# A change to a kernel

A Trainium2 kernel in Tile. Each change is traced through the code before it is run; then its result is given, and at the end why.

## The inputs

From the reference program:

~~~python
D_MODEL = 1024
BATCH = 1
SEQ = 256
DEPTH = 1
N_META = 16
HEAD_DIM = 64
ATTN_HEADS = (D_MODEL // 2) // HEAD_DIM
KV_HEADS = 2
GQA_GROUP = ATTN_HEADS // KV_HEADS
ATTN_WIDTH = ATTN_HEADS * HEAD_DIM
KV_WIDTH = KV_HEADS * HEAD_DIM
LRU_WIDTH = D_MODEL // 2
LRU_BLOCKS = 8
LRU_BLOCK = LRU_WIDTH // LRU_BLOCKS
LRU_C = 8.0
CONV_WIDTH = 4
WINDOW = 128
BLOCK = 128
PAD = BLOCK - N_META
MIX_WIDTH = ATTN_WIDTH + LRU_WIDTH
IN_WIDTH = ATTN_WIDTH + 2 * KV_WIDTH + 2 * LRU_WIDTH
D_FF = 4 * D_MODEL
EPS = 1e-6
NEG = -1e30
HEAD_DIM_2 = 128
N_HEADS_MOBA = 8
N_HEADS_GDN = 8
MOBA_WIDTH = N_HEADS_MOBA * HEAD_DIM_2
GDN_WIDTH = N_HEADS_GDN * HEAD_DIM_2
MOBA_BLOCK = 256
MOBA_TOPK = 3
MOBA_Q_CHUNK = 32
GDN_CHUNK = 64
ROPE_THETA = 10000.0
D_FF_2 = -(-8 * D_MODEL // (3 * 256)) * 256
PLE_DIM = 256
IN_SIZES = (MOBA_WIDTH, MOBA_WIDTH, MOBA_WIDTH, 3 * GDN_WIDTH, GDN_WIDTH,
            N_HEADS_GDN, N_HEADS_GDN, D_MODEL, D_MODEL)
IN_WIDTH_2 = int(sum(IN_SIZES))
def setup_inputs(seed=0):
    out = dict(first_inputs(seed))
    for name, value in second_inputs(seed + 1).items():
        if name != "x":
            out[name + "_2"] = value
    return out
def setup_inputs(seed=0):
    import zlib
    import numpy as np
    out = dict(_drawn_inputs(seed))
    spreads = {}
    factors = {'b_a': 30.738, 'b_x': 8.0, 'attn_sinks': 8.0}
    for name, (base, spread) in spreads.items():
        noise = np.random.default_rng([zlib.crc32(name.encode()), seed]).standard_normal(out[name].shape)
        drawn = base * np.exp(spread * noise) if base else spread * noise
        out[name] = __import__('jax').numpy.asarray(drawn.astype(out[name].dtype))
    for name, factor in factors.items():
        out[name] = (out[name] * factor).astype(out[name].dtype)
    return out
~~~

## The kernel

This version passes the check below. Parts that the changes do not touch are left out, as marked.

~~~python
from contextlib import ExitStack
import numpy as np
import concourse.bass as bass
from concourse import mybir
from concourse._compat import with_exitstack
F32 = mybir.dt.float32
F32R = mybir.dt.float32r
BF16 = mybir.dt.bfloat16
AF = mybir.ActivationFunctionType
ALU = mybir.AluOpType
AX = mybir.AxisListType
PSUM = bass.MemoryType.PSUM
P = 128
D = 1024
KD = D // P
T = 256
NM = 16
GW = 544
TM = T + NM
EPS = 1e-6
NEG = -1e30
NW, NR, NG, TAIL = 9, 3, 38, 5
HOP, AHEAD, SLACK, LEAD, URGENT = 0.2, 1.2, 0.0, 1.4, 2
ADD, SUB, MUL, MAX = ALU.add, ALU.subtract, ALU.mult, ALU.max
CST = {}
_off = 0
for _n, _w in (("mask_a", 144), ("mask_b", 256), ("mask_c", 256), ("mle", 128), ("mgt", 128),
               ("lvl", 3 * 128), ("nsl", 128), ("bd", 128), ("eye", 16), ("tri", 128), ("cos", 256), ("sin", 256)):
    CST[_n] = (_off, _w)
    _off += _w
NCST = _off
VEC = {}
_off = 0
for _n, _w in (("conv_w", 16), ("conv_b", 4), ("b_a", 4), ("b_x", 4), ("lam", 4), ("conv2", 96), ("gdn", 1)):
    VEC[_n] = (_off, _w)
    _off += _w
NVEC = _off
ROWS = {"g_pre_mix": 0, "g_post_mix": 1, "g_pre_ffn": 2, "g_post_ffn": 3, "ln_pre_mix": 4,
        "ln_post_mix": 5, "ln_pre_ffn": 6, "ln_post_ffn": 7, "ln_ple": 8}
WARM, KEEP = 8, (1, 1)
FIRST = "x0 x1 x2 x3 k0 k1 q0 q1 y0 y1"
MIXED = "01234567"
ORDER = "0 1 ga 2 3 pa z gb"
SAME = dict(act=0.1, dve=0.12, pool=0.1, pe=0.0, dma=0.0)
class Clock:
    def __init__(self):
        self.now = dict.fromkeys(("act", "dve", "pool", "pe", "dma"), 0.0)
        self.done, self.read, self.by = {}, {}, {}
        self.bank, self.user = {}, {}
    def of(self, *tiles):
        return max((self.done.get(t.tensor.name, 0.0) for t in tiles), default=0.0)
    def step(self, eng, cost, outs, ins):
        t = self.now[eng]
        for n in ins:
            t = max(t, self.done.get(n, 0.0) + (HOP if self.by.get(n) != eng else SAME[eng]))
            if n in self.bank:
                t = max(t, self.bank[n] if self.user.get(n) != eng else 0.0)
        for n in outs:
            if n in self.bank:
                t = max(t, self.read.get(n, 0.0), self.done.get(n, 0.0) if self.by.get(n) != eng else 0.0)
        end = t + cost
        self.now[eng] = end - 2.0 if eng == "dma" else end
        for n in ins:
            self.read[n] = max(self.read.get(n, 0.0), end)
            if n in self.bank:
                self.bank[n], self.user[n] = end, eng
        for n in outs:
            self.done[n], self.by[n] = end, eng
class Soon(tuple):
    pass
class Timed:
    def __init__(self, clock, eng, name):
        self.clock, self.eng, self.name = clock, eng, name
    def __getattr__(self, op):
        call = getattr(self.eng, op)
        def f(*args, **kw):
            r = call(*args, **kw)
            aps = [(k, x) for k, x in list(enumerate(args)) + list(kw.items()) if hasattr(x, "tensor")]
            outs = [x.tensor.name for k, x in aps if k in (0, "out", "accum_out")]
            ins = [x.tensor.name for k, x in aps if k not in (0, "out", "accum_out")]
            o = args[0] if args else kw["out"]
            n = o.free_size()
            if "dma" in op:
                self.clock.step("dma", 2.0 + 3.1e-6 * n * o.partition_size() * 4, outs, ins)
                return r
            if self.name == "pe":
                if op == "transpose":
                    cost = 0.11
                elif kw["rhs"].dtype == F32R:
                    cost = max(0.104, 0.422e-3 * n)
                else:
                    cost = max(0.207, 1.69e-3 * n)
            elif self.name == "act":
                cost = 0.06 + 0.833e-3 * n + (0.093 if "accum_out" in kw else 0.0)
            elif self.name == "dve":
                m = max(x.free_size() for k, x in aps)
                cost = 0.07 + 1.04e-3 * m + (0.06 if op == "scalar_tensor_tensor" else 0.0)
            else:
                cost = 0.46 if kw.get("op") == ALU.pow else 0.09 + 2.1e-3 * n
            self.clock.step(self.name, cost, outs, ins)
            return r
        return f
@with_exitstack
def griffin_then_moba_gdn_kernel(ctx: ExitStack, tc, a, out):
    nc = tc.nc
    clk = Clock()
    act, dve, pool, pe, dma = (Timed(clk, e, n) for e, n in (
        (nc.scalar, "act"), (nc.vector, "dve"), (nc.gpsimd, "pool"), (nc.tensor, "pe"), (nc.sync, "dma")))
    cp = ctx.enter_context(tc.tile_pool(name="cp", bufs=1))
    wp = ctx.enter_context(tc.tile_pool(name="wp", bufs=NW))
    hp = ctx.enter_context(tc.tile_pool(name="hp", bufs=1))
    pp = ctx.enter_context(tc.tile_pool(name="pp", bufs=8, space=PSUM))
    dp = ctx.enter_context(tc.tile_pool(name="dp", bufs=1, space=bass.MemoryType.DRAM))
    ctx.enter_context(tc.manual_schedule())
    def pt():
        t = pp.tile([P, 512], F32, tag="ps", name="ps")
        clk.bank[t.tensor.name] = 0.0
        return t
    def gt(n=512, dt=F32, nm="g"):
        return hp.tile([P, GW], dt, tag="g", name=nm, bufs=NG)[:, :n]
    def gr(nm="gr"):
        return [gt(dt=F32R, nm=nm) for _ in range(2)]
    def small(nm, shape, bufs=1):
        return hp.tile(list(shape), F32, tag=nm, name=nm, bufs=bufs)
    def a3(ap, n):
        return ap.rearrange("p (a b) -> p a b", a=n)
    def bc4(ap, n=4):
        return ap.unsqueeze(1).to_broadcast([P, n, ap.shape[1]])
    def bcr(ap, n, w=P):
        return ap.unsqueeze(2).to_broadcast([P, n, w])
    def blk(j):
        return slice(j * P, (j + 1) * P)
    def sub(tiles, k):
        if k // 2 >= len(tiles) or tiles[k // 2] is None:
            return None
        return [x[:, (k % 2) * T:(k % 2 + 1) * T] for x in tiles[k // 2]]
    def mm(o, l, r, start=True, stop=True):
        pe.matmul(o, lhsT=l, rhs=r, start=start, stop=stop)
    def mm3(o, l, r, start, stop):
        mm(o, l[0], r[0], start, False)
        mm(o, l[0], r[1], False, False)
        mm(o, l[1], r[0], False, stop)
    def hilo(src, hi, lo, eng=None):
        act.activation(hi, src, AF.Copy)
        (eng or dve).tensor_tensor(lo, src, hi.bitcast(F32), op=SUB)
    def tr4(src):
        ps = pt()
        for j in range(4):
            pe.transpose(ps[:, blk(j)], src[:, blk(j)], ident)
        return ps
    ident = cp.tile([P, P], F32, name="ident")
    cst = cp.tile([P, NCST], F32, name="cst")
    vec = cp.tile([P, NVEC], F32, name="vec")
    bcv = cp.tile([P, 24], F32, name="bcv")
    mhalf = cp.tile([P, 8], F32, name="mhalf")
    ones = cp.tile([P, 1], F32, name="ones")
    def C(n, i=0, w=None):
        o, full = CST[n]
        return cst[:, o + i:o + i + (full if w is None else w)]
    def V(n, i, w=1):
        o, _ = VEC[n]
        return vec[:, o + i:o + i + w]
    jobs, posts, sides = [], [], []
    END = object()
    pos = dict(dma=0, prep=0, base=0, use=0, free=0)
    flat, raws, wts, half, extras, lows = [], {}, {}, [], {}, []
    def job(srcs, fn):
        jobs.append((srcs, fn))
    def weight_dma():
        i = pos["dma"]
        if i < len(flat):
            raws[i] = wp.tile([P, D], F32, tag="raw", name="raw", bufs=NR)
            clk.now["dma"] = max([clk.now["dma"]] + lows[i - NR:i - NR + 1] * (i >= NR))
            dma.dma_start(raws[i], flat[i])
            pos["dma"] += 1
            if i in extras:
                extras[i]()
    def low_eng(i, j):
        return pool if (i, j) in ((0, 0), (1, 0), (1, 1)) else dve
    def prep():
        i = pos["prep"]
        if not half:
            assert i < pos["free"] + NW
            while pos["dma"] <= i:
                weight_dma()
            half[:] = [wp.tile([P, D], F32R, tag=n, name=n) for n in ("whi", "wlo")]
            hilo(*[x[:, 0:512] for x in [raws[i]] + half], low_eng(i, 0))
            return
        hilo(*[x[:, 512:D] for x in [raws.pop(i)] + half], low_eng(i, 1))
        lows.append(clk.of(half[1]))
        wts[i] = tuple(half)
        half.clear()
        pos["prep"] += 1
        while pos["dma"] < min(len(flat), pos["prep"] + NR):
            weight_dma()
    def arrival():
        return clk.of(raws[pos["prep"]]) if pos["prep"] in raws else 1e9
    def prefetch():
        while pos["prep"] < min(len(flat), pos["free"] + NW) and (
                pos["prep"] < pos["use"] + URGENT or
                max(clk.now["act"], clk.now["dve"], arrival()) < clk.now["pe"] + AHEAD):
            prep()
    def weight(j):
        i = pos["base"] + j
        pos["use"] = max(pos["use"], i + 1)
        while pos["prep"] <= i:
            prep()
        return wts[i]
    def free(j):
        pos["free"] = pos["base"] + j
        for i in [i for i in wts if i < pos["free"]]:
            del wts[i]
    def advance(s):
        y = next(s[1], END)
        if y is END:
            sides.remove(s)
        else:
            s[0] = () if y is None else y if isinstance(y, (tuple, list)) else (y,)
        return y is not END and y is not None
    def side(g, first=False):
        s = [(), g]
        sides.insert(0 if first else len(sides), s)
        advance(s)
    def tick(weights=True):
        for fn in posts[:]:
            posts.remove(fn)
            fn()
        for s in sides[:]:
            while s in sides and clk.of(*s[0]) + HOP <= clk.now["pe"] + (LEAD if isinstance(s[0], Soon) else SLACK):
                if not advance(s):
                    break
        if weights:
            prefetch()
    def idle():
        for fn in posts[:]:
            posts.remove(fn)
            fn()
        ts = [clk.of(*s[0]) + HOP for s in sides]
        if ts:
            i = ts.index(min(ts))
            clk.now["pe"] = max(clk.now["pe"], ts[i])
            advance(sides[i])
        prefetch()
    def run():
        for srcs, _ in jobs:
            flat.extend(srcs)
        for srcs, fn in jobs:
            if pos["base"]:
                tick()
            fn()
            free(len(srcs))
            pos["base"] += len(srcs)
        while posts or sides:
            idle()
    def kview(w, n):
        return [[x[:, i * (D // n):(i + 1) * (D // n)] for i in range(n)] for x in w]
    def gain(n, scale=None, eng=dma):
        t = [gt(nm="gain") for _ in range(2)]
        for j in range(2):
            eng.dma_start(t[j], a["rows"][ROWS[n], j * 512:(j + 1) * 512].partition_broadcast(P))
            if scale is not None:
                pool.tensor_scalar(t[j], t[j], scale, None, op0=MUL)
        return t
    def pow_mhalf(dst, ss, scale, eps, eng):
        r, c = ss.shape
        ms = small("ms", (P, 8), 8)
        eng.tensor_scalar(ms[:r, :c], ss, scale, eps, op0=MUL, op1=ADD)
        pool.tensor_tensor(dst, ms[:r, :c], mhalf[:r, :c], op=ALU.pow)
    def sq_half(ss, j, src):
        r = src.shape[0]
        junk = hp.tile([P, 512], BF16, tag="junk", name="junk", bufs=2)
        act.activation(junk[:r], src, AF.Square, scale=1.0 / 32, accum_out=ss[:r, j:j + 1])
    def rstd(ss, r, eps):
        ms = small("ms", (P, 8), 8)
        dve.scalar_tensor_tensor(ms[:r, 0:1], in0=ss[:r, 0:1], scalar=eps, in1=ss[:r, 1:2], op0=ADD, op1=ADD)
        pool.tensor_tensor(ms[:r, 1:2], ms[:r, 0:1], mhalf[:r, 0:1], op=ALU.pow)
        return ms[:r, 1:2]
    def norm_of(hv, eps=EPS):
        ss = small("ss", (P, 2), 8)
        for j in range(2):
            sq_half(ss, j, hv[j])
        return rstd(ss, hv[0].shape[0], eps)
    def now(g):
        for _ in g:
            pass
    def u_T(us, dst, col):
        r = us[0].shape[0]
        for j in range(2):
            yield us[j]
            ps = a3(pt(), 4)
            for k in range(4):
                pe.transpose(ps[:, k, :r], us[j][:, blk(k)], ident[:r, :r])
            hilo(ps[:, :, :r], dst[0][:, 4 * j:4 * j + 4, col:col + r], dst[1][:, 4 * j:4 * j + 4, col:col + r])
    def uT_tiles():
        return [hp.tile([P, KD, TM], F32R, tag=f"uT{i}", name=f"uT{i}") for i in range(2)]
    def ucol(u, c0, n):
        return lambda k: [x[:, k, c0:c0 + n] for x in u]
    def ws_pair(src, rhs, post):
        st = {}
        def fn(m):
            if m == 0:
                st["ps"] = pt()
            w = kview(weight(0), KD)
            for k in range(KD):
                mm3(st["ps"][:, m * T:(m + 1) * T], [x[k] for x in w], when(lambda: rhs(k)), k == 0, k == KD - 1)
                if k % 2:
                    tick()
            if m == 1:
                posts.append(lambda: post(st["ps"]))
        for m in range(2):
            job([src[m]], lambda m=m: fn(m))
    def ws_one(src, rhs, n, post):
        def fn():
            ps = pt()
            w = kview(weight(0), KD)
            for k in range(KD):
                mm3(ps[:, :n], [x[k] for x in w], rhs()(k), k == 0, k == KD - 1)
                if k % 2:
                    tick()
            posts.append(lambda: post(ps))
        job([src], fn)
    def tok_mm(ps, t, kk, w, u, cols=slice(0, 512)):
        w = kview(w, 2)
        for k in range(2):
            mm3(ps[t][:, 0:cols.stop - cols.start], [x[:, 2 * kk + k, blk(t)] for x in u], [x[k][:, cols] for x in w],
                kk == 0 and k == 0, kk == 3 and k == 1)
            tick()
    def tok_group(src, u, post):
        st = {}
        def fn(kk):
            if kk == 0:
                st["ps"] = [pt(), pt()]
            for t in range(2):
                tok_mm(st["ps"], t, kk, weight(0), u())
                if kk == 3:
                    posts.append(lambda t=t: post(st["ps"], t))
        for kk in range(4):
            job([src[kk]], lambda kk=kk: fn(kk))
    def tok_split(groups, after=None, cut=()):
# ... lines 340 to 342 left out
            def part(g, t, ks):
                u = U.get("next") or U["u"]
                for kk in ks:
                    c = 0
                    for x, n in zip(ps[g][t], widths[g]):
                        cols = slice(c, c + n)
                        tok_mm({t: x}, t, kk, weight(4 * g + kk), u, cols)
                        if kk == 3:
                            posts.append(lambda x=x, cols=cols: groups[g][1]({t: x}, t, *([cols] if cut else [])))
                        c += n
# ... lines 353 to 368 left out
    def when(u):
        while u() is None:
            idle()
        return u()
    def ko1(acc, w, u, j, t, first, last):
        mm3(acc[t][j], [x[:, blk(t)] for x in u], [x[j] for x in w], first, last)
    def ko(acc, src, u, first):
        def fn():
            if first:
                acc[:] = [[pt(), pt()] for t in range(2)]
            w = kview(weight(0), 2)
            for t in range(2):
                for j in range(2):
                    ko1(acc, w, when(u), j, t, first, False)
                    tick()
        job([src], fn)
# ... lines 385 to 401 left out
    def chain_norm(g1, hv, eps, g2, dst, raw_T=False):
# ... lines 403 to 431 left out
        return chain
    def softplus(dst, src, n):
        e = small("sp_e", (P, 16))[:, :n]
        act.activation(e, src, AF.Abs)
        act.activation(e, e, AF.Exp, scale=-1.0)
# ... lines 437 to 447 left out
        pool.tensor_scalar(s, src, 0.0, None, op0=MAX)
        pool.tensor_tensor(dst, s, p, op=ADD)
    def softmax4(parts, scale, sink, norm):
        mx = small("s_m", (P, 4), 4)
        sm = small("s_r", (P, 8), 4)
        for i, (s, src, mask, red) in enumerate(parts):
# ... lines 454 to 473 left out
    hh = [hp.tile([P, D], F32, name=f"h{t}") for t in range(2)]
    h = [[x[:, 0:512], x[:, 512:1024]] for x in hh]
    e_d = dp.tile([P, 2048], F32, name="e_d")
    praw = gt()
    wab = [gt() for i in range(2)]
    U = {}
    G = {}
    xmt = wp.tile([P, D], F32, tag="whi", name="xmt")
# ... lines 482 to 484 left out
    xg = wp.tile([P, D], F32, tag="wlo", name="xg")
# ... lines 486 to 495 left out
    def lru_consts():
        dve.tensor_scalar(hb, V("b_a", 0, 8), 0.5, None, op0=MUL)
        dve.tensor_scalar(nl, V("lam", 0, 4), -1.0, None, op0=MUL)
        softplus(spl, nl, 4)
        pool.tensor_scalar(c4[:, 0:4], spl, -4.0, None, op0=MUL)
        pool.tensor_scalar(c4[:, 4:8], spl, 4.0, None, op0=MUL)
    def x_dma():
        dma.dma_start(hh[1], a["x"][P:T, :])
    def vec_dma():
        dma.dma_start(vec, a["vec"])
    def attn_dma():
        dma.dma_start(bcv, a["bc"].partition_broadcast(P))
        dma.dma_start(cst[:, :400], a["cst"][:, :400])
    def cst_dma():
        dma.dma_start(cst[:, 400:], a["cst"][:, 400:])
    extras.update({0: x_dma, 1: vec_dma, 3: lambda: dma.dma_start(wab[0], a["wab"][0]), 4: lambda: dma.dma_start(wab[1], a["wab"][1]),
                   7: attn_dma, 20: cst_dma})
    def start():
# ... lines 514 to 518 left out
        for _ in range(WARM):
            mm(gps[0][:, 0:P], warm, warm)
        for j in range(2):
            mm(gps[j], warm, xg[:, j * 512:(j + 1) * 512])
        def keep(n):
            for _ in range(n):
                mm(accs[1][1][:, 0:P], warm, warm)
        def square(hv):
            ss = small("ss", (P, 2), 8)
            for j in range(2):
                sq_half(ss, j, hv[j])
            return ss
        def scaled(hv, rs, j0=0):
            r = hv[0].shape[0]
            us = [gt(nm="u")[:r] for x in hv]
            for j, x in enumerate(hv):
                dve.scalar_tensor_tensor(us[j], in0=x, scalar=rs, in1=gps[j0 + j][:r], op0=MUL, op1=MUL)
            return us
        def ple(c, j, ts=(0, 1)):
            w = kview(wts.get(pos["base"] + c) or half, 2)
            for t in ts:
                ko1(accs, w, [x[:, c * T:(c + 1) * T] for x in pT], j, t, c == 0, c == 1)
        ss0 = square(h[0])
        rs0 = rstd(ss0, P, EPS)
        pT = gr()
        hilo(praw, *pT)
        ssm = square(xm)
        us0 = scaled(h[0], rs0)
# ... lines 547 to 553 left out
        keep(KEEP[1])
        now(t0)
        ss1 = square(h[1])
        usm = scaled(xm[:1], rsm)
# ... lines 558 to 563 left out
        us1 = scaled(h[1], rs1)
        now(u_T(usm, u, 0))
        now(u_T(us1, u, NM + P))
        ple(1, 0)
        prep()
        prep()
        ple(1, 1)
        def spill():
            lru_consts()
            for t in range(2):
                for j in range(2):
                    yield
                    ev = gt(nm="ev")
                    act.activation(ev, accs[t][j], AF.Copy)
                    k = 2 * t + j
                    dma.dma_start(e_d[:, k * 512:(k + 1) * 512], ev)
        side(spill())
    job([a["wple"][0], a["wple"][1]], start)
    w1 = a["w1in"]
    S1 = dict(q=[], kv=[], mix=[None] * 4, lru=[], conv=[])
    def uc(c0, n):
        return lambda k: [x[:, k, c0:c0 + n] for x in U["u"]]
    def kv_post(c, ps):
        t = gt(TM)
        act.activation(t, ps[:, :TM], AF.Copy)
        S1["kv"].append(t)
        if c == 1:
            side(v_tok(t))
    def v_tok(vT):
        yield vT
        ps = pt()
        pe.transpose(ps[:NM, 0:P], vT[:, 0:NM], ident)
        for t in range(2):
            pe.transpose(ps[:, blk(1 + t)], vT[:, NM + t * P:NM + (t + 1) * P], ident)
        vtok = S1["vtok"] = a3(gt(3 * P), 3)
        dve.tensor_copy(vtok[:NM, 0, :], ps[:NM, 0:P])
        dve.tensor_copy(vtok[:, 1:3, :], a3(ps[:, P:3 * P], 2))
    def attn(j):
        qt, kT = S1["q"][j], S1["kv"][0]
        yield qt, kT
        pss = [pt(), pt()]
        for t in range(2):
            for b in range(2):
                r = slice(64 * b, 64 * b + 64)
                c, c0 = (slice(0, 144), 0) if t == 0 else (slice(144, 400), NM)
                mm(pss[b][:, c], qt[r, blk(t)], kT[r, c0:c0 + c.stop - c.start])
        sink = bcv[:, j:j + 5:4].unsqueeze(2).to_broadcast([P, 2, 2])
        s = [gt(400), gt(400)]
# ... lines 612 to 617 left out
        for b in range(2):
# ... lines 619 to 621 left out
            for kt in range(2):
                pe.transpose(ps[1][:, blk(2 * b + kt)], p1[:, blk(kt)], ident)
        act.activation(pT_[0][:, 0:T], ps[0][:, 0:T], AF.Copy)
        act.activation(pT_[0][:NM, T:], ps[0][:NM, T:], AF.Copy)
        act.activation(pT_[1], ps[1], AF.Copy)
        while "vtok" not in S1:
            yield
        vtok = S1["vtok"]
        yield [vtok] + pT_
        po = pt()
        for b in range(2):
            r = slice(64 * b, 64 * b + 64)
            def pv(i, k, n=P):
                return pT_[i][:n, blk(k)]
            mm(po[r, 0:P], vtok[:NM, 0, r], pv(0, 2 + b, NM), True, False)
            mm(po[r, 0:P], vtok[:, 1, r], pv(0, b), False, True)
            mm(po[r, P:T], vtok[:, 1, r], pv(1, 2 * b), True, False)
            mm(po[r, P:T], vtok[:, 2, r], pv(1, 2 * b + 1), False, True)
        if S1["mix"][j // 2] is None:
            S1["mix"][j // 2] = gr("mixT")
        hilo(po[:, :T], *sub(S1["mix"], j))
    def q_post(c, ps):
        x = gt()
        act.activation(x, ps, AF.Copy)
        S1["q"] += [x[:, 0:T], x[:, T:2 * T]]
        for m in range(2):
            side(attn(2 * c + m))
    def xr_post(j, ps):
        c, m = divmod(j, 2)
        if m == 0:
            S1["lru"].append(dict(xc=gt(GW), at=gt(GW), m2=gt(GW), th=[gt(GW), gt(GW)]))
        L = S1["lru"][c]
        cols = slice(m * TM, (m + 1) * TM)
        x = L["xc"][:, cols]
        act.activation(x, ps[:, :TM], AF.Identity, scale=V("conv_w", 12 + j), bias=V("conv_b", j))
        for s in (1, 2, 3):
            dve.scalar_tensor_tensor(x[:, s:], in0=ps[:, :TM - s], scalar=V("conv_w", 4 * (3 - s) + j),
                                     in1=x[:, s:], op0=MUL, op1=ADD)
        side(lru_gates(L, j, cols))
    def lru_gates(L, j, cols):
        yield L["xc"]
        pg = []
        for i in range(2):
            pg.append(pt())
            mm(pg[i][:, :TM], wab[i][:, blk(j)], L["xc"][:, cols])
        for i in range(2):
            act.activation(L["th"][i][:, cols], pg[i][:, :TM], AF.Tanh, scale=0.5, bias=hb[:, 4 * i + j:4 * i + j + 1])
        act.activation(L["at"][:, cols], L["th"][0][:, cols], AF.Exp, scale=c4[:, j:j + 1], bias=c4[:, j:j + 1])
        act.activation(L["th"][0][:, cols], L["th"][0][:, cols], AF.Tanh, scale=c4[:, 4 + j:5 + j],
                       bias=c4[:, 4 + j:5 + j])
        if j % 2 == 0:
            return
# ... lines 674 to 678 left out
        if j == 1:
            return
        yield [X["m2"] for X in S1["lru"]]
        for X in S1["lru"]:
            act.activation(X["m2"], X["m2"], AF.Sqrt, scale=0.0625)
        yield [X["m2"] for X in S1["lru"]]
        for X in S1["lru"]:
            pool.tensor_tensor(X["xc"], X["xc"], X["m2"], op=MUL)
            for m in range(2):
# ... lines 688 to 690 left out
    def yr_post(c, ps):
        y, y2 = gt(), gt()
        act.activation(y, ps, AF.Copy)
        act.activation(y2, ps, AF.Square)
        side(rec(c, y, y2))
    def rec(c, y, y2):
        yield y2
        dve.tensor_scalar(y2, y2, 0.044715, 1.0, op0=MUL, op1=ADD)
        pool.tensor_tensor(y2, y2, y, op=MUL)
        yield y2
        act.activation(y2, y2, AF.Tanh, scale=float(np.sqrt(2.0 / np.pi)))
        yield y2
        dve.scalar_tensor_tensor(y, in0=y2, scalar=1.0, in1=y, op0=ADD, op1=MUL)
        while "done" not in S1["lru"][c]:
            yield
        yield S1["lru"][c]["m2"]
        pool.tensor_tensor(a3(y, 2), a3(y, 2), a3(S1["lru"][c]["m2"], 2)[:, :, NM:], op=MUL)
        yield y
        t = gr("mixT")
        hilo(y, *t)
        S1["mix"][2 + c] = t
    for part in FIRST.split():
        c = int(part[1])
        if part[0] == "x":
            ws_one(w1[c], lambda: uc(0, TM), TM, lambda ps, c=c: xr_post(c, ps))
        elif part[0] == "k":
            ws_one(w1[4 + c], lambda: uc(0, TM), TM, lambda ps, c=c: kv_post(c, ps))
        elif part[0] == "q":
            ws_pair(w1[6 + 2 * c:8 + 2 * c], uc(NM, T), lambda ps, c=c: q_post(c, ps))
        else:
            ws_pair(w1[10 + 2 * c:12 + 2 * c], uc(NM, T), lambda ps, c=c: yr_post(c, ps))
    def gains(*names):
        def load():
            for key, n in names:
                new = gain(n)
                if key in G:
                    G[key][:] = new
                else:
                    G[key] = new
        return load
    def new_u():
        if "next" not in U:
            U["next"] = uT_tiles()
        return U["next"]
    def boundary_chain(eps):
        g1, g2 = [None, None], [None, None]
        return g1, g2, chain_norm(g1, h, eps, g2, new_u)
    def kouter(src, us, chain, load):
        acc = []
        n = len(us)
        for c in range(n - TAIL):
            ko(acc, src[c], us[c], c == 0)
            if c == 0:
                posts_at(load)
        ko_tail(acc, [src[c] for c in range(n - TAIL, n)], us[n - TAIL:], chain)
    def posts_at(fn):
        srcs, body = jobs[-1]
        def wrapped():
            posts.append(fn)
            body()
        jobs[-1] = (srcs, wrapped)
    def load_gains(pairs_):
        def load():
            for dst, n in pairs_:
                dst[:] = gain(n)
        return load
    g1, g2, ch = boundary_chain(EPS)
    kouter([a["w1out"][int(c)] for c in MIXED], [lambda c=int(c): sub(S1["mix"], c) for c in MIXED], ch,
           load_gains([(g1, "g_post_mix"), (g2, "g_pre_ffn")]))
    def hm4(t, r, hms):
        ps = tr4(r)
        for c in range(2):
            hilo(a3(ps[:, c * T:(c + 1) * T], 2), *[a3(x, 2)[:, :, blk(t)] for x in hms[c]])
    def ffn(n, first, up, down, chain, load):
        acc = []
        hms = [None] * n
        first(hms)
        def u_of(k):
            return lambda: sub(hms, k)
        done = 0
        nd = 2 * n
        for c in range(2, n + 1):
            if c < n:
                up(c, hms)
            if c == 4:
                posts_at(load)
            while done < min(2 * c if c > 2 else 2, nd - TAIL) and done < 2 * (c - 1) + (0 if c < n else 2):
                ko(acc, down[done], u_of(done), done == 0)
                done += 1
# ... lines 780 to 783 left out
    def hm_of(r, c, hms):
        t = gr("hm")
        hilo(r, *t)
        hms[c] = t
    def first1(hms):
        def post(ps, t):
            if t == 0:
                hms[0], hms[1] = gr("hm"), gr("hm")
            x = gt()
            act.activation(x, ps[t], AF.Relu)
            dve.tensor_tensor(x, x, x, op=MUL)
            def g_():
                yield x
                hm4(t, x, hms)
            side(g_())
        tok_split([(a["ff1t"][0], post)])
    def up1(c, hms):
        def post(ps):
            r = gt()
            act.activation(r, ps, AF.Relu)
            dve.tensor_tensor(r, r, r, op=MUL)
            hm_of(r, c, hms)
        ws_pair(a["ff1"][2 * c:2 * c + 2], uc(0, T), post)
    g1, g2, ch = boundary_chain(EPS)
    ffn(16, first1, up1, a["ff2"], ch, load_gains([(g1, "g_post_ffn"), (g2, "ln_pre_mix")]))
    beta, hbeta, gl, xx, eg, es = (small(n, (P, 2, 8)) for n in ("beta", "hbeta", "gl", "xx", "eg", "es"))
    glr = [hp.tile([P, 2, 8], F32R, name=f"glr{i}") for i in range(2)]
    mle = hp.tile([P, P], F32R, name="mle")
    nbe, ea, hgn = small("nbe", (P, 8)), small("ea", (P, 8)), small("hgn", (P, 1))
    def f2(ap):
        return ap.rearrange("p a b -> p (a b)")
    def gdn_gates():
        raw = gt(P)
        act.dma_start(raw, a["wba"])
        yield raw
        wba = [x[:, :P] for x in gr()]
        hilo(raw, *wba)
        yield wba
        ps = pt()
        for k in range(KD):
            mm3(ps[:16, 0:T], [x[:, 16 * k:16 * k + 16] for x in wba], uc(0, T)(k), k == 0, k == KD - 1)
        ba = gt()
        act.activation(ba[:16, 0:T], ps[:16, 0:T], AF.Copy)
        yield ba
        ps = pt()
        for t in range(2):
            pe.transpose(ps[:, t * 16:(t + 1) * 16], ba[:16, blk(t)], ident[:16, :16])
        for t in range(2):
            act.activation(hbeta[:, t, :], ps[:, t * 16:t * 16 + 8], AF.Tanh, scale=0.5)
            dve.tensor_tensor(xx[:, t, :], ps[:, t * 16 + 8:t * 16 + 16], bcv[:, 16:24], op=ADD)
        act.activation(ea, bcv[:, 8:16], AF.Exp)
        dve.tensor_scalar(beta, hbeta, 0.5, 0.5, op0=MUL, op1=ADD)
        dve.tensor_scalar(hbeta, hbeta, 0.25, 0.25, op0=MUL, op1=ADD)
# ... lines 837 to 840 left out
        for t in range(2):
            dve.scalar_tensor_tensor(gl[:, t, :], in0=gl[:, t, :], scalar=-1.0, in1=ea, op0=MUL, op1=MUL)
        hilo(f2(gl), f2(glr[0]), f2(glr[1]))
        act.activation(mle, C("mle"), AF.Copy)
        yield gl
        ps = pt()
        mm(ps[:, 0:16], C("mle"), f2(gl))
        mm(ps[:, 16:32], C("mgt"), f2(gl))
        act.activation(f2(eg), ps[:, 0:16], AF.Exp)
        act.activation(f2(es), ps[:, 16:32], AF.Exp)
        dve.scalar_tensor_tensor(nbe, in0=beta[:, 1, :], scalar=-1.0, in1=eg[:, 1, :], op0=MUL, op1=MUL)
    def rope_half(ps, t, dst):
        x = a3(ps[t], 4)
        dve.tensor_tensor(a3(dst, 4), x, bc4(C("cos", t * P, P)), op=MUL)
        tmp = gt()
        for i in range(2):
            dve.tensor_tensor(a3(tmp, 4)[:, :, 64 * i:64 * i + 64], x[:, :, 64 - 64 * i:128 - 64 * i],
                              bc4(C("sin", t * P + 64 * i, 64)), op=MUL)
        pool.tensor_tensor(dst, dst, tmp, op=ADD)
    def moba2(q, k, v, i, dst):
        yield q + k
        c = [blk(2 * i + b) for b in range(2)]
        qk = []
        for src in (q, k):
            ps = pt()
            for b in range(2):
                for t in range(2):
                    pe.transpose(ps[:, blk(2 * b + t)], src[t][:, c[b]], ident)
            x = gt()
            act.activation(x, ps, AF.Copy)
            qk.append(x)
        yield qk
        pss = [pt(), pt()]
        for t in range(2):
            n = (t + 1) * P
            for b in range(2):
                mm(pss[t][:, b * n:(b + 1) * n], qk[0][:, blk(2 * b + t)], qk[1][:, b * T:b * T + n])
        s = [gt(T), gt()]
        pr = [s[t][:, b * n:(b + 1) * n] for t, n in ((0, P), (1, T)) for b in range(2)]
# ... lines 880 to 887 left out
        pT_ = [gt(), gt()]
        act.activation(pT_[0][:, 0:T], ps[0][:, 0:T], AF.Copy)
        act.activation(pT_[1], ps[1], AF.Copy)
        yield pT_ + v
        po = pt()
        for b in range(2):
            mm(po[:, b * T:b * T + P], v[0][:, c[b]], pT_[0][:, blk(b)])
            for kt in range(2):
                mm(po[:, b * T + P:(b + 1) * T], v[kt][:, c[b]], pT_[1][:, blk(2 * b + kt)], kt == 0, kt == 1)
        t = gr("yaT")
        hilo(po, *t)
        dst.append(t)
    S2 = dict(ya=[], yb=[None] * 4, ma=[], gz=[], tgb=[], mg=[], qkv=[{}, {}], f=[None] * 4)
    def tok_post(n, i, ps, t):
        x = S2["qkv"][i].setdefault(n, [None, None])
        x[t] = gt()
        if n == "v":
            act.activation(x[t], ps[t], AF.Copy)
        else:
            rope_half(ps, t, x[t])
        if n == "v" and t == 1:
            grp = [S2["qkv"][i][m] for m in "qkv"]
            for j in range(2):
                side(moba2(*grp, j, S2["ya"]))
            S2["qkv"][i] = None
    def tok_args(n, i):
        return a["w2" + n][i], lambda ps, t: tok_post(n, i, ps, t)
    tok_split([tok_args("q", 0), tok_args("k", 0)], lambda: side(gdn_gates()))
    for n, i in (("v", 0), ("q", 1), ("k", 1), ("v", 1)):
        tok_group(tok_args(n, i)[0], lambda: U["u"], tok_args(n, i)[1])
    def tanh_post(lst):
        def post(ps):
            t = gt()
            act.activation(t, ps, AF.Tanh, scale=0.5)
            lst.append(t)
        return post
    def pa_post(c):
        def post(ps):
            dve.scalar_tensor_tensor(S2["ma"][c], in0=S2["ma"][c], scalar=1.0, in1=ps, op0=ADD, op1=MUL)
        return post
    def z_post(ps):
        th = gt()
        act.activation(th, ps, AF.Tanh, scale=0.5)
        dve.scalar_tensor_tensor(th, in0=th, scalar=1.0, in1=ps, op0=ADD, op1=MUL)
        S2["gz"].append(th)
    def pb_post(c):
        def post(ps):
            tg = S2["tgb"][c]
            dve.scalar_tensor_tensor(tg, in0=tg, scalar=1.0, in1=ps, op0=ADD, op1=MUL)
            pool.tensor_tensor(tg, tg, S2["ma"][c], op=ADD)
            def g_():
                yield tg
                t = gr("mgT")
                hilo(tg, *t)
                S2["mg"].append(t)
            side(g_())
        return post
    def qkv_post(p, q):
        def post(ps):
            f = S2["f"][p] or dict(heads=(2 * p, 2 * p + 1))
            S2["f"][p] = f
            xc = gt()
            for m in range(2):
                col = 4 * (q * 8 + f["heads"][m])
                o = m * T
                act.activation(xc[:, o:o + T], ps[:, o:o + T], AF.Copy, scale=V("conv2", col + 3))
                for s in (1, 2, 3):
                    dve.scalar_tensor_tensor(xc[:, o + s:o + T], in0=ps[:, o:o + T - s],
                                             scalar=V("conv2", col + 3 - s), in1=xc[:, o + s:o + T],
                                             op0=MUL, op1=ADD)
            th = gt()
            def g_():
                yield xc
                act.activation(th, xc, AF.Tanh, scale=0.5)
                yield th
                dve.scalar_tensor_tensor(xc, in0=th, scalar=1.0, in1=xc, op0=ADD, op1=MUL)
                f["qkv"[q] + "2"] = xc
                if q == 0:
                    gm = f["gm"] = gr("gm")
                    h0 = f["heads"][0]
                    for i in range(2):
                        c = glr[i][:, :, h0:h0 + 2].rearrange("p t h -> p h t").unsqueeze(3)
                        pool.tensor_tensor(gm[i].rearrange("p (h t n) -> p h t n", h=2, t=2),
                                           c.to_broadcast([P, 2, 2, P]),
                                           C("mgt").unsqueeze(1).unsqueeze(1).to_broadcast([P, 2, 2, P]), op=MUL)
                    f["sq"] = gt()
                    yield xc
                    act.activation(f["sq"], xc, AF.Square)
                if q == 2:
                    side(gdn(f, p))
            side(g_())
        return post
    def flat_rows(sc):
        return sc.rearrange("(j b) (r c) -> (b r) j c", j=4, r=16)
    def gdn(f, p):
        heads, q2, k2, v2 = f["heads"], f["q2"], f["k2"], f["v2"]
        sq = f.pop("sq")
        gm = f.pop("gm")
        yield sq, k2
        st, rqk, aq = small("st", (P, 8), 2), small("rqk", (P, 8), 2), small("aq", (P, 4), 4)
        ss = pt()
        for j in range(4):
            mm(ss[:, j:j + 1], sq[:, blk(j)], ones)
        kt = tr4(k2)
        dve.tensor_copy(st[:, 0:4], ss[:, 0:4])
        for j in range(4):
            act.activation(sq[:, blk(j)], kt[:, blk(j)], AF.Square, accum_out=st[:, 4 + j:5 + j])
        yield st
        pow_mhalf(rqk, st, 1.0, 4e-6, dve)
        yield gm
        pd = pt()
        for i in range(2):
            mm(pd, mle, gm[i], i == 0, i == 1)
        dec = gt()
        act.activation(dec, pd, AF.Exp)
        del gm
        yield rqk
        kn = k2
        dve.tensor_tensor(a3(kn, 4), a3(kt, 4), bcr(rqk[:, 4:8], 4), op=MUL)
        dve.tensor_scalar(aq, rqk[:, 0:4], float(P) ** -0.5, None, op0=MUL)
        yield kn
        knT = gt()
        act.activation(knT, tr4(kn), AF.Copy)
        ps = tr4(v2)
        vb = v2
        for i in range(2):
            dve.tensor_tensor(a3(vb[:, i * T:(i + 1) * T], 2), a3(ps[:, i * T:(i + 1) * T], 2),
                              bcr(hbeta[:, :, heads[i]], 2), op=MUL)
        yield knT, dec
        A = gt()
        pg = pt()
        for j in range(4):
            mm(pg[:, blk(j)], knT[:, blk(j)], knT[:, blk(j)])
        for j in range(4):
            dve.scalar_tensor_tensor(A[:, blk(j)], in0=pg[:, blk(j)],
                                     scalar=beta[:, j % 2, heads[j // 2]:heads[j // 2] + 1],
                                     in1=dec[:, blk(j)], op0=MUL, op1=MUL)
        pg = pt()
        for j in range(4):
            mm(pg[:, blk(j)], q2[:, blk(j)], knT[:, blk(j)])
        at = dec
        dve.tensor_tensor(at, pg, dec, op=MUL)
        def level(lv):
            m = gt()
            pool.tensor_tensor(a3(m, 4), a3(A, 4), bc4(C("lvl", lv * P, P)), op=MUL)
            return m
        sc = [dp.tile([32, T], F32, name=f"sc{p}{i}") for i in range(2)]
        X, Y, W = gt(), gt(), gt()
# ... lines 1036 to 1044 left out
        atT = gt()
        act.activation(atT, tr4(at), AF.Copy)
        yield w
        w = w.rearrange("p (r c) -> p r c", r=16)
# ... lines 1049 to 1064 left out
        for lv in range(3):
            if lv:
                M, ahead = ahead, level(2) if lv == 1 else None
            yield Y
            if lv == 1:
                dve.transpose(X, Y)
            elif lv == 2:
                dve.tensor_copy(X, tr4(Y))
            yield M
            pq = pt()
            for j in range(4):
                mm(pq[:, blk(j)], M[:, blk(j)], Y[:, blk(j)])
            Q = gt()
            act.activation(Q, pq, AF.Copy)
            yield X, Q
            py = pt()
            for j in range(4):
                mm(py[:, blk(j)], X[:, blk(j)], Q[:, blk(j)])
            dve.tensor_tensor(Y, Y, py, op=SUB)
        del W, w, cmp
        del A, M, ahead, X, Q, sq, at, dec, kn
        yield Y, vb
        vn, ks = gt(), gt()
        pv = pt()
        for i in range(2):
            mm(pv[:, blk(i)], Y[:, blk(2 * i)], vb[:, blk(2 * i)])
        for i in range(2):
            pe.transpose(pv[:, blk(2 + i)], knT[:, blk(2 * i)], ident)
        act.activation(a3(vn, 4)[:, 0::2, :], a3(pv[:, 0:T], 2), AF.Copy)
        dve.tensor_tensor(a3(ks[:, 0:T], 2), a3(pv[:, T:], 2), bcr(es[:, 0, heads[0]:heads[0] + 2], 2), op=MUL)
        yield ks, vn
        pS = pt()
        for i in range(2):
            mm(pS[:, blk(i)], ks[:, blk(i)], vn[:, blk(2 * i)])
        S = ks[:, T:2 * T]
        act.activation(S, pS[:, 0:T], AF.Copy)
        yield S
        pr = pt()
        for i in range(2):
            mm(pr[:, blk(i)], knT[:, blk(2 * i + 1)], S[:, blk(i)])
        for i in range(2):
            mm(pr[:, blk(2 + i)], q2[:, blk(2 * i + 1)], S[:, blk(i)])
        R = gt()
        for i in range(2):
# ... lines 1109 to 1117 left out
        po = pt()
# ... lines 1119 to 1142 left out
        hilo(gz, *t)
    def pairs_of(src, rhs, post, cs=range(4)):
        for c in cs:
            ws_pair(src[2 * c:2 * c + 2], rhs, post(c))
    def qkv_jobs(p):
        for q in range(3):
            ws_pair(a["w2qkv"][6 * p + 2 * q:6 * p + 2 * q + 2], uc(0, T), qkv_post(p, q))
# ... lines 1150 to 1161 left out
    g1, g2, ch = boundary_chain(4 * EPS)
# ... lines 1163 to 1166 left out
        def post_g(ps, t):
            x = gt()
            act.activation(x, ps[t], AF.Tanh, scale=0.5)
            dve.scalar_tensor_tensor(x, in0=x, scalar=1.0, in1=ps[t], op0=ADD, op1=MUL)
            st[t] = x
        def post_u(ps, t):
            if t == 0:
                hms[0], hms[1] = gr("hm"), gr("hm")
            dve.tensor_tensor(st[t], st[t], ps[t], op=MUL)
            def g_():
                yield st[t]
                hm4(t, st[t], hms)
            side(g_())
        tok_split([(a["ffgt"][0], post_g), (a["ffut"][0], post_u)])
    def up2(c, hms):
        st = {}
        def post_g(ps):
            r = st["r"] = gt()
            act.activation(r, ps, AF.Tanh, scale=0.5)
            dve.scalar_tensor_tensor(r, in0=r, scalar=1.0, in1=ps, op0=ADD, op1=MUL)
        def post_u(ps):
            r = st["r"]
            dve.tensor_tensor(r, r, ps, op=MUL)
            hm_of(r, c, hms)
        ws_pair(a["ffg"][2 * c:2 * c + 2], uc(0, T), post_g)
        ws_pair(a["ffu"][2 * c:2 * c + 2], uc(0, T), post_u)
    g1 = [None, None]
    E = []
# ... lines 1195 to 1197 left out
        def g_():
            for t in range(2):
                ev = [gt(nm="e") for j in range(2)]
                for j in range(2):
                    k = 2 * t + j
                    dma.dma_start(ev[j], e_d[:, k * 512:(k + 1) * 512])
                yield ev
                rs = norm_of(ev)
                yield rs
                for j in range(2):
                    dve.scalar_tensor_tensor(ev[j], in0=ev[j], scalar=rs, in1=g[j], op0=MUL, op1=MUL)
                E.append(ev)
        side(g_())
    ffn(11, first2, up2, a["ffdown"], chain_norm(g1, h, 4 * EPS, None, new_u, True), load_e)
    def fin(j):
        def post(ps, t, c):
            r = gt()[:, c]
            act.activation(r, ps[t][:, 0:c.stop - c.start], AF.Tanh, scale=0.5)
            dve.scalar_tensor_tensor(r, in0=r, scalar=1.0, in1=E[t][j][:, c], op0=ADD, op1=MUL)
            (dve if t else pool).tensor_tensor(r, r, h[t][j][:, c], op=ADD)
            dma.dma_start(out[blk(t), j * 512 + c.start:j * 512 + c.stop], r)
        return post
    tok_split([(a["wpg"][j], fin(j)) for j in range(2)], cut=([512], [256, 256]))
    run()
def _ws(w):
    k, n = w.shape
    return np.ascontiguousarray(
        w.reshape(k // P, P, n // P, P).transpose(2, 1, 0, 3)).reshape(n // P, P, k)
def _ko(w):
    return np.ascontiguousarray(w.reshape(w.shape[0] // P, P, w.shape[1]))
def _tok(w):
    k, n = w.shape
    return np.ascontiguousarray(
        w.reshape(4, 2, P, n // 512, 512).transpose(3, 0, 2, 1, 4)).reshape(n // 512, 4, P, 1024)
# ... lines 1232 to 1287 left out
    def cols(v, n):
        return v.reshape(-1, n, P).transpose(2, 0, 1).reshape(P, -1)
# ... lines 1290 to 1299 left out
def kernel(**inputs):
# ... lines 1301 to 1304 left out
    arrays, aps = {}, {}
    for name, arr in layout(inputs).items():
        arrays["in_" + name] = arr
        aps[name] = nc.dram_tensor("in_" + name, arr.shape, F32, kind="ExternalInput").ap()
    out = nc.dram_tensor("out_0", (T, D), F32, kind="ExternalOutput").ap()
# ... lines 1310 to 1314 left out
~~~

## The check

Each version is built for the chip and then run in the instruction-level simulator with its race detector on. The run must end, and the outputs must be finite and agree with the reference within bounds. A version can fail by a data race, a semaphore race, a deadlock, NaN or inf, wrong values, a read of memory that it has not written, or a refusal by the build. The simulator fills memory that was never written with NaN and refuses most reads of bytes that still belong to an earlier tile. Tile gives a tile its slot at its first write; tiles of one tag take their slots in the order in which the code first writes them, while other ready work may be reordered; a deadlock over slots is found when the kernel is built.

## Change 1, to the kernel above

~~~diff
--- before.py
+++ after.py
@@ -40,7 +40,7 @@
 WARM, KEEP = 8, (1, 1)
 FIRST = "x0 x1 x2 x3 k0 k1 q0 q1 y0 y1"
 MIXED = "01234567"
-ORDER = "0 1 ga 2 3 pa z gb"
+ORDER = "0 1 ga 2 pa 3 z gb"
 SAME = dict(act=0.1, dve=0.12, pool=0.1, pe=0.0, dma=0.0)
 class Clock:
     def __init__(self):
@@ -91,12 +91,16 @@
                 else:
                     cost = max(0.207, 1.69e-3 * n)
             elif self.name == "act":
-                cost = 0.06 + 0.833e-3 * n + (0.093 if "accum_out" in kw else 0.0)
+                extra = sum(hasattr(kw.get(k), "tensor") for k in ("accum_out", "scale", "bias"))
+                cost = (0.051 if ins[0] in self.clock.bank else 0.093) + 0.833e-3 * n + 0.093 * extra
             elif self.name == "dve":
-                m = max(x.free_size() for k, x in aps)
-                cost = 0.07 + 1.04e-3 * m + (0.06 if op == "scalar_tensor_tensor" else 0.0)
+                cost = 0.07 + 1.04e-3 * max(x.free_size() for k, x in aps)
+            elif kw.get("op") == ALU.pow:
+                cost = 0.3 + 0.165 * n
+            elif op == "tensor_scalar":
+                cost = 0.175 + 3.33e-3 * n + 0.09 * (len(aps) - 2)
             else:
-                cost = 0.46 if kw.get("op") == ALU.pow else 0.09 + 2.1e-3 * n
+                cost = 0.15 + 2.1e-3 * n
             self.clock.step(self.name, cost, outs, ins)
             return r
         return f
~~~

### Trace

1. The diff, hunk by hunk.
 - `ORDER`: the tokens become `0 1 ga 2 pa 3 z gb`. The `pa` jobs move ahead of the qkv jobs of pair 3. Touched: the job sequence in `jobs`, the indices of `flat`, and lifetimes in tag `g` (38 slots) and tag `ps` (8 banks).
 - `Timed`, act branch: a new fixed cost chosen by `ins[0] in self.clock.bank`, plus 0.093 for each tensor-valued `accum_out`, `scale` or `bias`.
 - `Timed`, dve branch: the 0.06 surcharge of `scalar_tensor_tensor` is gone.
 - `Timed`, pool branch: pow costs 0.3 + 0.165n, `tensor_scalar` has its own line, the rest 0.15 + 2.1e-3n.
 No operand, shape, tile width or semaphore changes. The costs feed `clk.step`, hence `tick`, `idle` and `prefetch`, hence the program order of side work.

2. Can the new act line throw while the program is built? `ins` holds tensor names whose key is neither 0, `out` nor `accum_out`. For `act.activation(hi, src, AF.Copy)` the keys are 0 and 1, so `ins = [src]`. For `act.activation(junk[:r], src, AF.Square, scale=1.0 / 32, accum_out=...)`, `ins` is again `[src]`. For `act.activation(x, ps[:, :TM], AF.Identity, scale=V(...), bias=V(...))` positional arguments are listed first, so `ins[0]` is the PSUM name. `act.dma_start(raw, a["wba"])` returns inside `if "dma" in op` before the branch. Every printed act compute call has a source; lines of `start` are left out and are not judged.

3. Does `sum(hasattr(kw.get(k), "tensor") for k in (...))` handle floats and missing keys? `hasattr(None, "tensor")` and `hasattr(0.5, "tensor")` are False and count zero. Two tensor operands in `xr_post` give 0.186. It is plain Python arithmetic and changes no instruction.

4. Pool branches. `pool.tensor_tensor(ms[:r, 1:2], ..., op=ALU.pow)` has n = 1: 0.465, near the old 0.46; with n = 8 in `pow_mhalf` it is 1.62. `pool.tensor_scalar(c4[:, 0:4], spl, -4.0, None, op0=MUL)` has two APs, so `len(aps) - 2` is 0. A memset would fall to the last branch, which uses only `n`. No negative cost arises from a printed call, so each engine's `now` still grows.

5. Does `pa` in its new place read something not yet produced? `pa_post` reads and writes `S2["ma"][c]`. The name pairs with `ga`, whose `tanh_post(lst)` appends; `ga` stays before `pa`, and `tick` at the start of the next job empties `posts` in order. The token parser falls in the omitted lines 1150 to 1161, so the exact wiring is unseen, but `ORDER` holds the same tokens and no dependency between `pa` and `3` is printed.

6. The right-hand side of `pa` comes from `ya`. `ws_pair` evaluates `when(lambda: rhs(k))`, and `sub` returns None while `k // 2 >= len(tiles)`. Could `when` spin for ever? `idle` picks the smallest `clk.of(*s[0]) + HOP`; a side that yielded nothing has `s[0] = ()` and time 0.2, so it is always picked. If a `gdn` were spinning on `gz` (z is later) while `ya` was short, the loop would not end. That needs `ya` incomplete at `pa`. The last `moba2` sides start after the v group with i = 1; between it and `pa` stand pair 0 (6 jobs), pair 1 (6), `ga`, and pair 2 (6). Each `ws_pair` job ticks four times and costs about 24 matmuls of at least 0.104, over 2.5 units. `moba2` has about five stages. These 26 jobs give over 60 units, so `ya` has four entries long before.

7. Is the `ya` order still by head pair? `dst.append(t)` runs in order of completion. The two sides are created j = 0 then j = 1, `tick` scans `sides[:]` in that order, and each engine's `now` is monotone, so work emitted first is done first; a tie in `idle` goes to the earlier index. `ts.index(min(ts))` takes the first. Scaling costs does not reverse two identical chains in what is printed. `gz`, `tgb` and `kv` are appended from `posts`, which follow the jobs.

8. Other reads that rest on timing rather than on a yield: `glr` in `qkv_post` for q = 0, `beta`, `hbeta`, `es` in `gdn`. `gdn_gates` is started within the job of q0 and k0, and four token groups of four jobs each come before pair 0. Its chain has about five yields, starting with a DMA modelled as 2 plus about 0.2. Sixteen jobs leave ample room under the new costs, and slot `mle` is written by the same generator.

9. `rec` spins on `"done"` and `attn` on `vtok`. `FIRST` is unchanged: x0..x3 come six ws jobs and more before y0, so the lru chains, a few units longer on pool at most, end before `MIXED` begins to wait. `v_tok` is one stage after k1, while `mix` is first waited for after q and y jobs.

10. Tag `g`, 38 slots: does the new order raise the peak? Old order during pair 3: `ya` 4 × 2 = 8, `ma` 4, finished gdn 0 and 1 waiting on gz perhaps 4, gdn 2 at work about 16, pair 3's q2, k2, v2, sq, gm about 6: near 38. New order: during `pa` there is no pair 3, about 8 + 4 + 4 + 16 = 32; `pa` then ends the last reads of `ya`, so pair 3 runs with 8 fewer. `pa_post` writes in place and allocates nothing.

11. The other side of the move: z now follows pair 3 directly, so gdn 3 is younger when `gz` grows. Estimate: `ma` 4, results of three gdn about 6, gdn 3 about 16, `gz` 4 gives 30; `tgb` adds 4. This stays under 38, though parts of `gdn` are left out and the figure is approximate.

12. Tag `ps`, 8 banks. In the z phase: one bank for the job, one held by each gdn as `kt` across `yield st`, `yield gm`, `yield rqk`, and one or two in a stage. With two gdn overlapping that is about five. The slower modelled pow (1.62 against 0.46) keeps `kt` about one unit longer, less than one job. The ffn phases hold four accumulators plus one `ps` and a short transpose bank. A ninth holder does not show.

13. Rings of small tiles. `st` and `rqk` have 2 slots, used early in a gdn; starts are at least six jobs apart, and for 2 and 3 further apart now. `aq` has 4 for four gdn. `ms` has 8.

14. Weights. `prep` asserts `i < pos["free"] + NW`. `weight(j)` asks for at most base + 7 with free at least base, and `prefetch` tests the same bound before `prep`. NW = 9 is not affected by timing; `raws` fetches at most NR ahead of `prep`. `flat` is filled from `jobs` in order, so moved sources follow moved functions.

15. Hazards between engines. The reordered instructions stay on tracked tiles, and Tile derives the waits from access history, PSUM banks included. DRAM tiles `e_d` and `sc{p}{i}` are pool tiles with distinct names.

16. Weighing. No operand or wait was altered; values do not depend on emission order. The riskiest point is slot pressure in tag `g` or `ps` under a changed order of side work; the line that bounds it is `NG` = 38 against a peak that falls because `pa` retires `ya` before pair 3. The forecast is a pass, with a deadlock over slots as the main residual risk.

Verdict before the run: it passes the check (chance of passing: 83 in 100).

### Result

The version read memory that it had not written, or went out of bounds.

~~~text
RuntimeError: Attempt to read data for sbuf tensor mixT_962 (id: 155) accessed memory that's potentially conflicting with
  - u_197 (line 124, id: 61)
~~~

## Trying a fix

The message says that a read of `mixT_962` met bytes still owned by `u_197`, an earlier `u` tile of tag `g`. In `attn`, whichever head pair ends first sets `S1["mix"][j // 2]` and writes only 256 of its columns. That write takes the slot, and `sub` then returns either half, so `when` cannot hold back a `ko` matmul on the half that the other `attn` has not written. The message names no half and no change line; the new costs in `Timed` move the side work, whereas `ORDER` concerns later jobs. A repair can publish a pair only once both halves are written; doing so in `attn` leaves the costs alone. `first1` and `first2` publish `hms[0]` and `hms[1]` even before any write. The longer wait also needs `idle` to look past a side that yielded nothing.

~~~diff
--- before.py
+++ after.py
@@ -240,9 +240,12 @@
             posts.remove(fn)
             fn()
-        ts = [clk.of(*s[0]) + HOP for s in sides]
+        for s in [s for s in sides if not s[0]]:
+            advance(s)
+        live = [s for s in sides if s[0]]
+        ts = [clk.of(*s[0]) + HOP for s in live]
         if ts:
             i = ts.index(min(ts))
             clk.now["pe"] = max(clk.now["pe"], ts[i])
-            advance(sides[i])
+            advance(live[i])
         prefetch()
     def run():
@@ -642,7 +645,10 @@
             mm(po[r, P:T], vtok[:, 1, r], pv(1, 2 * b), True, False)
             mm(po[r, P:T], vtok[:, 2, r], pv(1, 2 * b + 1), False, True)
-        if S1["mix"][j // 2] is None:
-            S1["mix"][j // 2] = gr("mixT")
-        hilo(po[:, :T], *sub(S1["mix"], j))
+        mix = S1.pop(("part", j // 2), None)
+        if mix is None:
+            mix = S1[("part", j // 2)] = gr("mixT")
+        else:
+            S1["mix"][j // 2] = mix
+        hilo(po[:, :T], *sub([mix], j % 2))
     def q_post(c, ps):
         x = gt()
@@ -791,7 +797,8 @@
         hms[c] = t
     def first1(hms):
+        part, ended = [], []
         def post(ps, t):
             if t == 0:
-                hms[0], hms[1] = gr("hm"), gr("hm")
+                part[:] = [gr("hm"), gr("hm")]
             x = gt()
             act.activation(x, ps[t], AF.Relu)
@@ -799,5 +806,9 @@
             def g_():
                 yield x
-                hm4(t, x, hms)
+                hm4(t, x, part)
+                ended.append(t)
+                if len(ended) == 2:
+                    hms[0], hms[1] = part
+                    part.clear()
             side(g_())
         tok_split([(a["ff1t"][0], post)])
@@ -1174,11 +1185,16 @@
             dve.scalar_tensor_tensor(x, in0=x, scalar=1.0, in1=ps[t], op0=ADD, op1=MUL)
             st[t] = x
+        part, ended = [], []
         def post_u(ps, t):
             if t == 0:
-                hms[0], hms[1] = gr("hm"), gr("hm")
+                part[:] = [gr("hm"), gr("hm")]
             dve.tensor_tensor(st[t], st[t], ps[t], op=MUL)
             def g_():
                 yield st[t]
-                hm4(t, st[t], hms)
+                hm4(t, st[t], part)
+                ended.append(t)
+                if len(ended) == 2:
+                    hms[0], hms[1] = part
+                    part.clear()
             side(g_())
         tok_split([(a["ffgt"][0], post_g), (a["ffut"][0], post_u)])
~~~

A `ko` job now sees None until the second writer of its pair has emitted its `hilo`, so every column read has an earlier write. No tile or operand is added. The wait runs `idle`, which now advances empty sides once and still serves a side with a real wait, so a spinning `rec` cannot starve `attn`. The left-out `ko_tail` likely uses `when` too. Slot pressure in `g` or `ps` under the shifted order is the main risk left. Chance of passing: 77 in 100.

The patched version passed the check.

The run confirms that publishing only finished pairs clears the read (not run on a chip). It cures the fault with more order than needed: a finished half waits for its sibling, so that overlap is given up. No run tested the `attn`, `hms` or `idle` hunks alone. "The longer wait also needs `idle`" is unproven: no run showed a side starving another. `glr`, `beta` and `es` still rest on timing. What `ko_tail` does was a guess, since its lines are left out; with `TAIL` at 5 it takes chunks 3 to 7 of `MIXED`, so for chunk 3 the claim that every column read has an earlier write rests on it.

## Why change 1 failed

A flag that a consumer polls must cover every column it admits. `sub` tests one entry, `tiles[k // 2] is None`, for two column ranges with separate writers; the rule comes from the code and the message together. Before the change, these reads were protected only because both halves happened to be emitted first.

A chip would be harmed too: the read precedes the write in program order, so Tile's waits cannot supply the data and stale values enter the sum.

The trace in hindsight. Step 9 fell short. On `mix` it compared only times, `mix` being "first waited for after q and y jobs", and never asked what the wait tests. Step 6 did open `sub`, but only for `ya`, quoting the length test and leaving out `or tiles[k // 2] is None`. `ya` is safe because `moba2` fills a whole tile before `dst.append(t)`.

The printed `[None] * 4`, the allocation in `attn`, `sub` and `MIXED = "01234567"` show that chunks 0 and 1 share one flag, and the change rewrites timing.

Step 16's "values do not depend on emission order" is false for the same reason. Steps 10 to 13 spent their care on slots.

The trace named neither this fault nor the weak flag in `first1` and `first2`, where `hms[0], hms[1]` were set before `hm4` filled them. The patched version moves that flag behind both `hm4` calls, though no run failed there. Step 8 saw that `glr`, `beta` and `es` rest on timing, and left it at an estimate.

To carry over. When a change alters anything that decides emission order, such as a cost model, check for every readiness flag polled by a consumer whether each column it admits already has its write in program order. A flag set when a shared tile is allocated or half filled leaves the unwritten columns guarded only by timing.
